# A change to a kernel

A Trainium2 kernel in raw Bass. Each change is traced through the code before it is run; then its result is given, and at the end why.

## The inputs

From the reference program:

~~~python
D_MODEL = 1024
BATCH = 1
SEQ = 256
DEPTH = 2
DEC_BATCH = 1
DEC_SEQ = 64
PAST_LEN = 512
CHUNK = 64
QBLOCK = 128
HEAD_DIM = 64
GROUP_WIDTH = D_MODEL // 4
N_GH = GROUP_WIDTH // HEAD_DIM
RMS_EPS = 1e-6
ROPE_THETA = 10000.0
LRU_WIDTH = GROUP_WIDTH
LRU_BLOCKS = N_GH
LRU_BLOCK = LRU_WIDTH // LRU_BLOCKS
CONV_W = 4
LRU_C = 8.0
MLA_HEADS = N_GH
MLA_Q_RANK = GROUP_WIDTH
MLA_KV_RANK = GROUP_WIDTH // 2
MLA_NOPE = HEAD_DIM
MLA_ROPE = HEAD_DIM // 2
MLA_V = HEAD_DIM
RET_HEADS = N_GH
RET_DK = HEAD_DIM
RET_DV = HEAD_DIM
MLSTM_HEADS = N_GH
MLSTM_DK = HEAD_DIM
MLSTM_DV = HEAD_DIM
FFN_HIDDEN = -(-8 * D_MODEL // (3 * 256)) * 256
IN_SIZES = (LRU_WIDTH, LRU_WIDTH,
            MLA_Q_RANK, MLA_KV_RANK, MLA_ROPE,
            RET_HEADS * RET_DK, RET_HEADS * RET_DK, RET_HEADS * RET_DV, RET_HEADS * RET_DV,
            MLSTM_HEADS * MLSTM_DK, MLSTM_HEADS * MLSTM_DK, MLSTM_HEADS * MLSTM_DV, MLSTM_HEADS * MLSTM_DV,
            2 * MLSTM_HEADS)
~~~

The reference program's inputs, by name, type and shape:

~~~text
x_prompt: float32 [1, 256, 1024]
x_sample: float32 [1, 64, 1024]
cache_mla_ckv: float32 [2, 1, 512, 128]
cache_mla_krope: float32 [2, 1, 512, 32]
state_lru_h: float32 [2, 1, 256]
state_lru_conv: float32 [2, 1, 3, 256]
state_ret: float32 [2, 1, 4, 64, 64]
state_mlstm_C: float32 [2, 1, 4, 64, 64]
state_mlstm_n: float32 [2, 1, 4, 64]
state_mlstm_m: float32 [2, 1, 4]
norm_mix: float32 [2, 1024]
w_in: float32 [2, 1024, 2984]
lru_conv_w: float32 [2, 4, 256]
lru_conv_b: float32 [2, 256]
lru_wa: float32 [2, 4, 64, 64]
lru_ba: float32 [2, 256]
lru_wx: float32 [2, 4, 64, 64]
lru_bx: float32 [2, 256]
lru_lambda: float32 [2, 256]
mla_q_norm: float32 [2, 256]
mla_wq_b: float32 [2, 256, 384]
mla_qn_norm: float32 [2, 64]
mla_qr_norm: float32 [2, 32]
mla_kv_norm: float32 [2, 128]
mla_kr_norm: float32 [2, 32]
mla_wkv_b: float32 [2, 128, 512]
mla_kn_norm: float32 [2, 64]
mlstm_b_if: float32 [2, 8]
out_norm: float32 [2, 1024]
w_out: float32 [2, 1024, 1024]
norm_ffn: float32 [2, 1024]
w_gu: float32 [2, 1024, 5632]
w_down: float32 [2, 2816, 1024]
~~~

## The kernel

This version passes the check below. Parts that the changes do not touch are left out, as marked.

~~~python
from contextlib import ExitStack
import numpy as np
import concourse.bass as bass
from concourse import mybir
ALU = mybir.AluOpType
ACT = mybir.ActivationFunctionType
AX = mybir.AxisListType
F32 = mybir.dt.float32
P = 128
D = 1024
KT = D // P
SEQ, DEC, PAST = 256, 64, 512
DEPTH = 2
T = SEQ + DEC
TP = 384
NT = TP // P
G = 256
H, HD = 4, 64
# ... lines 19 to 54 left out
def constants():
# ... lines 56 to 67 left out
    pos = np.concatenate([np.arange(SEQ), PAST + np.arange(DEC), np.zeros(TP - T)]).astype(np.float32)
# ... lines 69 to 167 left out
def build(nc, I, O):
    with ExitStack() as ctx:
# ... lines 170 to 184 left out
        hT = sb("hT", [P, KT, TP])
        mixT = sb("mixT", [P, KT, T])
# ... lines 187 to 231 left out
        qlT = view(bstart, 2 * TP).rearrange("p (k n) -> p k n", k=2)
        qls = view(bstart + 2 * TP, 2 * TP).rearrange("p (k n) -> p k n", k=2)
# ... lines 234 to 236 left out
        qT = view(bstart + 896, TP)
# ... lines 238 to 255 left out
        work = sb("work", [P, WORK])
# ... lines 257 to 265 left out
        kf = part(2, TP)
# ... lines 267 to 275 left out
        wt = part(2, 576)
# ... lines 277 to 284 left out
        h3 = mixT[:, :, :].rearrange("p k n -> p (k n)")[:, 0:3 * 4 * HT].rearrange("p (s k n) -> p s k n", s=3, k=4)
        xgm = mixT
        hp = mixT[:, :, :].rearrange("p k n -> p (k n)").rearrange("p (s k n) -> p s k n", s=4, k=4)
# ... lines 288 to 311 left out
        bsq = [wt[:, 0, 0:T], pr[:, 640:640 + T]]
        zsq = [x.rearrange("p (n c) -> p n c", n=NT) for x in (wt[:, 1, 0:NT * P], pr[:, 0:NT * P])]
        sst = sb("sst", [P, 2, 2, HD])
        ycm = work[:, ytm_at:ytm_at + 2 * T].rearrange("p (k n) -> p k n", k=2)
        ysm = dhf[:, 0:2 * T].rearrange("p (k n) -> p k n", k=2)
# ... lines 317 to 323 left out
        r1 = sb("r1", [H, TP])
        r2 = sb("r2", [H, T])
        r3 = sb("r3", [H, DEC + H])
        nm = sb("nm", [H, TP])
# ... lines 328 to 342 left out
        before = {}
# ... lines 344 to 371 left out
        def need(eng, name, l, n, k=None):
            assert per.setdefault(name, n) == n, name
            eng.wait_ge(sem(name), l * n + (n if k is None else k))
        def stepper(eng, chain):
            def step(ins, name=None, bank_read=None):
                if bank_read is not None:
                    use, l = bank_read
                    k = banks[use][0]
                    ins.then_inc(read[k], 1)
                    eng.wait_ge(read[k], l * nfill[k] + order[use])
                    return
                k = name or chain
                made[k] = made.get(k, 0) + 1
                ins.then_inc(sem(k), 1)
                eng.wait_ge(sem(k), made[k])
# ... lines 387 to 517 left out
        def _(pool):
# ... lines 519 to 589 left out
            for l in range(DEPTH):
# ... lines 591 to 627 left out
                for x, n, masked, val in ((kT, KTILES * P, 64, NEG), (qT, TP, 0, 1.0)):
# ... lines 629 to 688 left out
                if l + 1 < DEPTH:
                    wait_filled(pool, f"yc{NQ - 1}", l)
                    for t, val in ((qh[HD:P, 0::2, :], 0.0), (qh[0:HD, 1::2, :], 0.0), (kf[:, :, T:TP], 0.0),
                                   (wt[:, :, T:576], 0.0), (qg[:, :, DEC:P], 0.0), (vaug[:, :, :, HD:HD + 1], 1.0)):
# ... lines 693 to 695 left out
        def _(pe):
# ... lines 697 to 703 left out
            def turn_x(ks):
                pe.wait_ge(sem(f"x_loaded{ks[0] // (KT // 2)}"), 64 if ks[0] == 0 else 48)
                for k in ks:
# ... lines 707 to 733 left out
            def feature(use, l, name, c, m, right=hT, ks=range(KT)):
                if ks[0] == 0:
# ... lines 736 to 738 left out
                for k in ks:
# ... lines 740 to 745 left out
                if ks[-1] == KT - 1:
                    fill(ins, use)
            def pair_product(name, l, p, opens=False, closes=False):
# ... lines 749 to 756 left out
                for k in range(KT // 2):
# ... lines 758 to 762 left out
                    ins = mm(bank(use, at * HT, HT), left, right, start=(opens and k == 0), stop=(k == KT // 2 - 1),
                             skip_group_check=True)
                if closes:
                    fill(ins, use)
            def feature_pair(name, l):
# ... lines 768 to 771 left out
                def one(use, at, left, right, opens=False):
                    for k in range(KT // 2):
                        ins = mm(bank(use, at * HT, HT), left(k), right(k), start=(opens and k == 0),
                                 stop=(k == KT // 2 - 1), skip_group_check=True)
# ... lines 776 to 816 left out
            def value_tiles(which, l, p):
# ... lines 818 to 820 left out
                if which == "rv":
                    need(pe, "wt_pad", l, 1)
                for t in range(NT):
                    ins = nc.tensor.transpose(bank(u, t * P, P), wt[:, p, t * P:(t + 1) * P], ident)
# ... lines 825 to 841 left out
            def head_out(use, l, h, wready, e, state, cross):
                claim(pe, use, l)
                need(pe, wready, l, H, h + 1)
                w = wt[:, h % 2, :]
# ... lines 846 to 856 left out
            def column_pair(use):
                def both(c, n, left, right, start, stop):
                    base = banks[use][0] * 512 + c
                    for a in range(2):
                        ins = mm(flat[a * HD:(a + 1) * HD, base:base + n], left(a), right(a), start=start, stop=stop,
                                 skip_group_check=True)
                    return ins
                return both
            def pair_out(p, l):
# ... lines 866 to 874 left out
                both(0, 256, values(0), lambda a: wt[:, a, 0:256], True, False)
                both(128, 128, values(1), lambda a: wt[:, a, 256:384], False, True)
                both(256, DEC, values(2), lambda a: wt[:, a, 448:512], False, False)
# ... lines 878 to 883 left out
            def pair_mean(p, l):
                claim(pe, f"cm{p}", l)
                need(pe, "c_sq", l, 2, p + 1)
                fill(mm(bank(f"cm{p}", 0, T), C("headmean"), ysm[:, p, :], start=True, stop=True), f"cm{p}")
# ... lines 888 to 902 left out
            for l in range(DEPTH):
# ... lines 904 to 1060 left out
                    u = f"bp{h}"
                    claim(pe, u, l)
                    need(pe, "probs", l, H, h + 1)
                    for a in (0, 128, 256, 448, 512, 640, 768, 896):
                        dst = bank(u, 384 if a == 448 else a, 128)
                        ins = nc.tensor.transpose(dst, pr[:, a:a + P], ident)
                    fill(ins, u)
                def weigh_values(p):
                    u = f"bo{p}"
                    claim(pe, u, l)
                    need(pe, "pT", l, H, 2 * p + 2)
                    both = column_pair(u)
                    values = lambda i: lambda a: vb[:, i, 2 * p + a, :]
                    both(0, 256, values(0), lambda a: pTs[a][:, 0:256], True, False)
                    both(128, 128, values(1), lambda a: pTs[a][:, 256:384], False, False)
                    both(256, DEC, values(2), lambda a: pTs[a][:, 384:384 + DEC], False, False)
                    for i in range(4):
                        ins = both(256, DEC, values(3 + i), lambda a: pTs[a][:, 512 + i * P:512 + i * P + DEC], False, i == 3)
                    fill(ins, u)
                def head_mean(p):
                    u = f"bm{p}"
                    claim(pe, u, l)
                    need(pe, "b_sq", l, 2, p + 1)
                    mm(bank(u, 0, T), C("headmean"), bsq[p], start=True, stop=False, skip_group_check=True)
                    for n in range(NT):
                        w_ = P if n < 2 else DEC
                        ins = mm(bank(u, n * P, w_), zsq[p][:, n, :], ident[:, 0:w_], start=False, stop=True,
                                 skip_group_check=True)
                    fill(ins, u)
                turn_keys(0, "q")
                pair_product("rv", l, 6, closes=True)
                pair_product("rv", l, 5, opens=True)
                need(pe, "vb_ready", l, KTILES)
                pe.wait_ge(sem("b_out"), l + 1)
                chunk_scores(0)
                for h in range(H):
                    if h + 1 < H:
                        turn_keys(h + 1)
                    between(h)
                    turn_probs(h)
                    if h + 1 < H:
                        chunk_scores(h + 1)
                    else:
                        need(pe, "conv_done", l, 1)
                        for t in range(2):
                            for u, w in ((f"ga{t}", wa), (f"gx{t}_", wx)):
                                claim(pe, u, l)
                                fill(mm(bank(u, 0, AW), w[:, l, t, :], xc[:, t, :], start=True, stop=True), u)
                        pair_product("rg", l, 3, opens=True)
                        pair_product("rg", l, 4, closes=True)
                    if h == 0:
                        feature("lx0", l, "lx", 0, P, ks=range(0, 4))
                        turn_out("dT", l, ytm, "y_d")
                        feature("lx0", l, "lx", 0, P, ks=range(4, KT))
                weigh_values(1)
                key_tiles("rkt", l, "rk_ready", 2)
                need(pe, "rq_ready", l, 2)
                pair_scores("c", l, 0)
                def project(n, ks):
                    u = f"o{n}"
                    if ks[0] == 6:
                        claim(pe, u, l)
                    wait_chunk(pe, f"o{n // 2}", l)
                    w = chunk(f"o{n // 2}", l, 256)
# ... lines 1125 to 1132 stand in the diff
                pair_out(0, l)
                pair_scores("c", l, 1)
                feature("lg1", l, "lg", P, P)
                pair_mean(0, l)
                for n in range(3):
                    project(n, (6, 7))
                pair_out(1, l)
                project(3, (6, 7))
                for n in range(4):
                    project(n, (2, 3))
                pair_mean(1, l)
                project(4, (6, 7, 2, 3))
                need(pe, "h_sq", l, 1)
                for t in range(2):
# ... lines 1147 to 1160 stand in the diff
                    if p in (3, 5, 6, 7):
                        need(pe, "mixed", l, MADE, NPAIR + i + 1)
                    for k in range(n):
                        left = {1: w[:, k, 0, 0, :], 2: w[:, k, 1, 0, :], 3: sums[:, i % MSLOTS, 2, k, :],
                                4: w[:, k, 1, 1, :], 5: w[:, k, 0, 1, :], 6: sums[:, i % MSLOTS, 0, k, :],
                                7: sums[:, i % MSLOTS, 1, k, :]}[p]
                        ins = mm(bank(use, at * HT, HT), left, right(k), start=(opens and k == 0 and at == 0),
                                 stop=(closes and k == n - 1), skip_group_check=True)
                    return ins
                def first_units():
                    claim(pe, "ms2", l)
                    claim(pe, "fa0", l)
                    claim(pe, "fb0", l)
                    wait_chunk(pe, "f0", l)
                    w = chunk("f0", l, 256)
                    def squares_sum(k, n):
                        need(pe, "squared", l, 2 * KT, KT + k + 1)
                        return mm(bank("ms2", 0, T), C("ones"), hT[:, k, 0:T], start=(n == 0), stop=(n == 1))
                    def plain(use, q, k):
                        need(pe, "x_gained", l, KT, k + 1)
                        return mm(bank(use, 0, T), w[:, k, q * P:(q + 1) * P], xg[:, k, :], start=(k == 0), stop=(k == KT - 1))
                    for k in range(5):
                        plain("fa0", 0, k)
                    need(pe, "sq_seven", l, 1)
                    squares_sum(0, 0)
                    fill(squares_sum(KT - 1, 1), "ms2")
                    for k in range(5, KT):
                        ins = plain("fa0", 0, k)
                    fill(ins, "fa0")
                    for k in range(KT):
                        ins = plain("fb0", 1, k)
                    fill(ins, "fb0")
                def hidden_units(j):
                    wait_chunk(pe, f"f{j}", l)
                    fa, fb, fc = f"fa{j}", f"fb{j}", f"fc{j}"
                    def raw_h(jj, t):
                        def right(k):
                            if j == 1:
                                need(pe, "h_ready", l, 4, k + 1)
                            return hT[:, 2 * k + jj, t * HT:(t + 1) * HT]
                        return right
                    def h_sum(n, made_n):
                        def right(k):
                            if j == 1 and k == 0:
                                need(pe, "h_sums", l, 4, made_n)
                            return hT[:, 2 * k, HT:T] if n is None else h3[:, n, k, :]
                        return right
                    claim(pe, fa, l)
                    product(fa, l, j - 1, 1, raw_h(0, 0), True, True)
                    product(fa, l, j - 1, 2, raw_h(1, 0), True, True)
                    if j > 1:
                        fill(product(fa, l, j - 1, 6, h_sum(1, 3), True, True), fa)
                    else:
                        claim(pe, fc, l)
                        product(fc, l, j - 1, 3, raw_h(1, 1), True, True)
                    claim(pe, fb, l)
                    product(fb, l, j - 1, 5, h_sum(0, 1), True, True)
                    fill(product(fb, l, j - 1, 7, h_sum(None, 2), True, True), fb)
                    if j > 1:
                        claim(pe, fc, l)
                        product(fc, l, j - 1, 3, raw_h(1, 1), True, True)
                    else:
                        fill(product(fa, l, j - 1, 6, h_sum(1, 3), True, True), fa)
# ... lines 1224 to 1227 left out
                def turn_y(t, ks, b_, at, ready):
                    w = P if t < 2 else DEC
                    need(pe, "x_new", DEPTH - 1, 2 * KT, KT + ready)
                    for n, k in enumerate(ks):
# ... lines 1232 to 1297 left out
        def _(act):
# ... lines 1299 to 1338 left out
            for l in range(DEPTH):
# ... lines 1340 to 1485 left out
                def pair_squares(p):
                    wait_filled(act, f"cp{p}", l)
                    step(A(ysm[:, p, :], bank(f"cp{p}", 0, T), ACT.Square), "c_sq")
                def pair_rstd(p):
                    wait_filled(act, f"cm{p}", l)
                    rsqrt_(l, ysm[:, p, :], bank(f"cm{p}", 0, T), 1, name="c_rstd", use=f"cm{p}")
                def head_squares(p):
                    wait_filled(act, f"bo{p}", l)
                    z = small[:, 140 + 6 * p:146 + 6 * p].rearrange("p (a n) -> p n a", a=2)
                    step(A(zsq[p].rearrange("p n (a e) -> p n a e", a=2), z.unsqueeze(3).broadcast_to([P, NT, 2, HD]),
                           ACT.Square, scale=EPS ** 0.5))
                    step(A(bsq[p], bank(f"bo{p}", 0, T), ACT.Square), "b_sq")
                def head_rstd(p):
                    wait_filled(act, f"bm{p}", l)
                    step(A(bsq[p], bank(f"bm{p}", 0, T), ACT.Ln), bank_read=(f"bm{p}", l))
                    step(A(bsq[p], bsq[p], ACT.Exp, scale=-0.5), "b_rstd")
                keys_copy(0)
                wait_filled(act, f"do{H - 1}", l)
                keys_copy(1)
                exponentials(0)
                pair_first("rv")
                need(act, "yms_d", l, 1)
                rsqrt_(l, yst[:, 1, :], yst[:, 0, :], HD, name="yrstd_d")
                probs_copy(0)
                exponentials(1)
                conv_input(0)
                keys_copy(2)
                for p in range(2):
                    value_copy("rv", "c", p)
                probs_copy(1)
                exponentials(2)
                keys_copy(3)
                conv_input(1)
                head_squares(0)
                probs_copy(2)
                exponentials(3)
                head_rstd(0)
                probs_copy(3)
                pair_first("rg")
                need(act, "ri_arg", l, 4)
                sigmoid(ri[:, :, :, :].rearrange("p g k n -> p (g k n)"), one_c[:, :], "ri")
                wait_filled(act, "rkt", l)
                step(A(ktm[:, :, :].rearrange("p t n -> p (t n)"), bank("rkt", 0, NT * G), ACT.Copy), "ktm_c")
                now_read(act, "rkt")
                head_squares(1)
                fl = lambda x: x[:, :, :].rearrange("p k n -> p (k n)")
                need(act, "ay", l, 1)
                step(A(fl(aw), fl(ay), ACT.Exp), "aw")
                step(A(fl(an), fl(aw), ACT.Ln), "an")
                need(act, "rg_arg", l, 1)
                sigmoid(raw[:, 0:2, :].rearrange("p k n -> p (k n)"), one_c[:, :], "rg_sig")
                gelu_input(0)
                if l == 0:
                    act.wait_ge(sem("lam"), 2)
                for t in range(2):
                    step(A(aa[:, t, :], ri[:, 0, t, :], ACT.Exp, scale=c8[:, 2 * l + t:2 * l + t + 1]))
                head_rstd(1)
                pair_squares(0)
                need(act, "ln_args", l, 1)
                step(A(fl(ln3), fl(ln3), ACT.Ln), "ln_done")
                gelu_input(1)
                pair_rstd(0)
                need(act, "av", l, 1)
                step(A(fl(aw), fl(aw), ACT.Exp, scale=0.5), "au")
# ... lines 1550 to 1558 stand in the diff
                squares(l, 1)
                norm_stat("ms2", l)
                act.preload_act_table_set("silu_and_others")
                need(act, "arena_f", l, 1)
                def gate_silu(j):
                    need(act, "gate_in", l, FT, j + 1)
                    if j >= 2:
                        need(act, "gated", l, FT, j - 1)
                    step(A(ps[:, 6 + j % 2, 0:T], cb[:, j % 2, 0:T], ACT.Silu), "silu")
                for j in range(1, FT):
                    wait_filled(act, f"fa{j}", l)
                    step(A(p1c[:, j % 2, :], bank(f"fa{j}", 0, HT), ACT.Copy), "p1_copied")
                    gate_silu(j - 1)
                gate_silu(FT - 1)
                act.preload_act_table_set("natural_log_exp_and_others")
                for q in range(NQ):
                    if l == DEPTH - 1 and q == NQ - 1:
                        for t in range(2):
                            act.wait_ge(sem("y_turned"), t + 1)
                            step(A(yout[:, t, 0:512], ps[:, 6 + t, :], ACT.Copy), "y_out")
                        act.wait_ge(sem("y_turned"), 3)
                        step(A(yout[0:DEC, 2, 0:512], ps[0:DEC, 0, :], ACT.Copy), "y_out_s")
                        act.wait_ge(sem("y_turned"), 5)
                        step(A(yout[:, 0:2, 512:768], ps[:, 1, :].rearrange("p (t n) -> p t n", t=2), ACT.Copy), "y_out")
                        act.wait_ge(sem("y_turned"), 6)
                        step(A(yout[0:DEC, 2, 512:768], ps[0:DEC, 2, 0:256], ACT.Copy), "y_out_s")
                    if l + 1 < DEPTH and q == NQ - 1:
                        past_copy(l + 1)
                    wait_filled(act, f"ya{q}", l)
                    step(A(p1c[:, q % 2, :], bank(f"ya{q}", 0, HT), ACT.Copy), "p1_copied")
                    if q > 0 and l + 1 < DEPTH:
                        squares(l + 1, 0, range(2 * q - 2, 2 * q))
                        mix_gains(l + 1, range(2 * q - 2, 2 * q))
            act.wait_ge(sem("y_turned"), 7)
            step(A(yout[0:DEC, 2, 768:1024], ps[0:DEC, 0, 0:256], ACT.Copy), "y_out_s")
            act.wait_ge(sem("y_turned"), 9)
            step(A(yout[:, 0:2, 896:1024], ps[:, 1, 0:256].rearrange("p (t n) -> p t n", t=2), ACT.Copy), "y_out")
            act.dma_start(O["ys"][0, :, 768:1024], yout[0:DEC, 2, 768:1024]).then_inc(sem("y_written"), 16)
        @block.vector
        def _(dve):
            step = stepper(dve, "dve_chain")
            v = nc.vector
            step(v.memset(dmx[:, 0:P], 0.0), "set_up")
            step(v.memset(eps_c[:, :], EPS), "set_up")
            step(v.memset(one_c[:, :], 1.0), "set_up")
            step(v.memset(xtm[DEC:P, 2, :], 0.0), "x_cleared")
            step(v.memset(hT[:, :, T:TP], 0.0), "x_cleared")
            for t in (mift[:, :, :], kf[:, :, T:TP], wt[:, :, T:576], qg[:, :, DEC:P], r1[:, T:TP], nm[:, T:TP],
                      qh[:, :, :]):
                step(v.memset(t, 0.0))
            step(v.memset(vaug[:, :, :, HD:HD + 1], 1.0))
            for k in range(KT):
                dve.wait_ge(sem("pre_filled"), k + 1)
                step(v.tensor_copy(xT[:, k, :], ps[:, k, 0:T]), "x_turned")
            def normalise(l, gain):
                need(dve, "rstd", l, 2, 1)
                for k in range(KT):
                    step(v.scalar_tensor_tensor(out=hT[:, k, 0:T], in0=xT[:, k, :], scalar=col(gain, l * KT + k),
                                                in1=rstd[:, :], op0=ALU.mult, op1=ALU.mult), "normed")
            def rope_t(x, out, heads):
                c2 = C("cos_t").rearrange("p (t n) -> p t n", t=NT)
                sn = C("sin_t").rearrange("p (t n) -> p t n", t=NT)
                if heads:
                    c2 = c2.unsqueeze(2).broadcast_to([P, NT, H, 32])
# ... lines 1623 to 1638 left out
            def group_out(l, use, k0, gated_):
                wait_filled(dve, use, l)
                for p in range(2):
                    gain = col("out_norm", l * KT + k0 + p)
                    if gated_:
                        ins = v.scalar_tensor_tensor(out=mixT[:, k0 + p, :], in0=bank(use, p * 512, T), scalar=gain,
                                                     in1=gate[:, p, :], op0=ALU.mult, op1=ALU.mult)
                    else:
                        ins = v.tensor_scalar(mixT[:, k0 + p, :], bank(use, p * 512, T), gain, None, ALU.mult)
# ... lines 1648 to 1679 left out
            for l in range(DEPTH):
# ... lines 1681 to 1742 left out
                def latent_sum():
                    step(v.memset(qlT[:, :, T:TP], 0.0), "qlat")
                    step(v.memset(qls[:, 0, T:TP], 0.0))
# ... lines 1746 to 1829 left out
                    dve.wait_ge(sem("small_loaded"), 16 * len(SMALL[4::2]))
                    dve.wait_ge(sem("tables_loaded"), NTABLES)
                need(dve, "glb", l, 1)
                need(dve, "mq_ready", l, 4)
                for p in range(2):
                    step(v.tensor_tensor(qg[:, 2 * p:2 * p + 2, 0:DEC], qh[:, 2 * p:2 * p + 2, SEQ:T],
                                         glb[:, H + p * DEC:H + (p + 1) * DEC].unsqueeze(1).broadcast_to([P, 2, DEC]),
                                         ALU.mult), "qg_d" if p else None)
                wait_bank_read(dve, "rT", l)
                def tails(h, src, e):
                    end = src[:, 255::128].unsqueeze(2).broadcast_to([P, NT, e])
                    return v.tensor_tensor(vw[:, h % 2, :, 0:e], vaug[:, :, h, 0:e], end, ALU.mult)
                def decay_arg(h):
                    if h < 2:
                        dve.wait_ge(sem("tables_loaded"), NTABLES + 32 * (l + 1))
                    else:
                        dve.wait_ge(sem("latents_loaded"), 80 * (l + 1))
                    for a, q0, n in ((0, 0, 256), (256, 128, 128), (448, 256, 64)):
                        step(v.tensor_tensor(dmx[:, a:a + n], r2b[h][:, q0:q0 + n], C("negmask")[:, a:a + n], ALU.add),
                             "dmx" if a == 448 else None)
                def d_out(h):
                    d_values(h)
                    d_state(h)
                def d_values(h):
                    u = f"do{h}"
                    wait_filled(dve, u, l)
                    o = bank(u, 0, 195).rearrange("p (t e) -> p t e", t=NT)
                    rr = yst[:, 2, 0:3]
                    step(v.scalar_tensor_tensor(out=rr, in0=o[:, :, HD], scalar=-1.0, in1=em[:, :, h],
                                                op0=ALU.mult, op1=ALU.max))
                    step(v.tensor_tensor(rr, rr, o[:, :, HD], ALU.max))
                    step(v.reciprocal(rr, rr))
                    step(v.tensor_tensor(ytm[:, :, h, :], o[:, :, 0:HD], rr.unsqueeze(2).broadcast_to([P, NT, HD]), ALU.mult))
                def d_state(h):
                    u = f"do{h}"
                    gstate = l * NSTATE + h
                    if gstate >= 2:
                        dve.wait_ge(sem("state_out"), gstate - 1)
                    step(v.tensor_copy(sst[0:HD + 1, h % 2, 0, :], bank(u, 200, 64, HD + 1)))
                    step(v.scalar_tensor_tensor(out=sst[0:HD + 1, h % 2, 1, :], in0=csn[:, l, h, :], scalar=glb[0:HD + 1, h:h + 1],
                                                in1=bank(u, 264, 64, HD + 1), op0=ALU.mult, op1=ALU.add), "state_d")
                    now_read(dve, u)
                need(dve, "vaug_d", l, 2)
                decay_arg(0)
                def key_rows():
                    for i in range(KTILES):
                        src = krr[:, i, :] if i < 3 else pkr[:, l, i - 3, :]
                        step(v.tensor_copy(kb[:, i, :, HD:], src.unsqueeze(1).broadcast_to([P, H, ROPE])))
                    need(dve, "k_rstd", l, 1)
                    k28 = kb[:, :, :, :].rearrange("p k h e -> p (k h) e")
                    step(v.tensor_tensor(k28[:, :, 0:HD], k28[:, :, 0:HD],
                                         small[:, 100:128].unsqueeze(2).broadcast_to([P, 28, HD]), ALU.mult), "kb_ready")
                for h in range(H):
                    need(dve, "decay_d", l, H, h + 1)
                    wait_filled(dve, f"ds{h}", l)
                    for a, n in SCORE_PARTS:
                        step(v.tensor_tensor(wt[:, h % 2, a:a + n], bank(f"ds{h}", a, n), dh[:, h % 2, a:a + n], ALU.mult))
                    now_read(dve, f"ds{h}")
                    step(tails(h, dh[:, h % 2, :], HD + 1), "w_d")
                    if h + 1 < H:
                        decay_arg(h + 1)
                    if h == 0:
                        key_rows()
                    if h > 0:
# ... lines 1894 to 1900 stand in the diff
                    cr = C("cross").rearrange("p (k n) -> p k n", k=2)
                    for p in range(2):
                        step(v.tensor_tensor(qg[:, 2 * p:2 * p + 2, 0:DEC], qh[:, 2 * p:2 * p + 2, SEQ:T],
                                             cr[:, p, :].unsqueeze(1).broadcast_to([P, 2, DEC]), ALU.mult),
                             "qg_c" if p else None)
                def queries(h):
                    wait_filled(dve, f"bq{h}", l)
                    if h > 0:
                        wait_filled(dve, f"bs{h - 1}", l)
                    step(v.tensor_scalar(qT[0:QD, :], bank(f"bq{h}", 0, TP, QD), gq[0:QD, l:l + 1], None, ALU.mult), "qT")
                    now_read(dve, f"bq{h}")
                def maxima(h):
                    wait_filled(dve, f"bs{h}", l)
                    for n, (a, w_) in enumerate(((0, 128), (128, 256), (448, 576))):
                        step(v.tensor_reduce(small[:, 128 + 3 * h + n:129 + 3 * h + n], bank(f"bs{h}", a, w_), AX.X, ALU.max,
                                             negate=True), "probs_max" if n == 2 else None)
                def head_result(p):
                    if p == 0:
                        wait_filled(dve, "rgb", l)
                    need(dve, "b_rstd", l, 2, p + 1)
                    step(v.scalar_tensor_tensor(out=mixT[:, 2 + p, :], in0=bank(f"bo{p}", 0, T),
                                                scalar=col("out_norm", l * KT + 2 + p), in1=bsq[p],
                                                op0=ALU.mult, op1=ALU.mult), "mix1" if p else None)
                    now_read(dve, f"bo{p}")
                def convolve(k):
                    step(v.memset(xpad[:, k, 0:3], 0.0))
                    need(dve, "xpad", l, 2, k + 1)
                    wj = lambda j: col("conv_w", l * 8 + j * 2 + k)
                    step(v.tensor_scalar(xc[:, k, :], xpad[:, k, 0:AW], wj(0), col("conv_b", 2 * l + k), ALU.mult, ALU.add))
                    for j in range(1, CONV):
                        step(v.scalar_tensor_tensor(out=xc[:, k, :], in0=xpad[:, k, j:j + AW], scalar=wj(j), in1=xc[:, k, :],
                                                    op0=ALU.mult, op1=ALU.add), "conv_done" if (k == 1 and j == 3) else None)
                def gates_in(t):
                    for g_, u in enumerate((f"ga{t}", f"gx{t}_")):
                        wait_filled(dve, u, l)
                        step(v.tensor_scalar(ri[:, g_, t, :], bank(u, 0, AW), col(("ba", "bx")[g_], 2 * l + t), SIG_MIN,
# ... lines 1937 to 1942 stand in the diff
                maxima(0)
                queries(1)
                group_tail(l, "d", ytm, 0)
                pair_result("rv")
                group_tail2(l, "d", ytm, 0)
                maxima(1)
                need(dve, "gate_d", l, 1)
                group_out(l, "dT", 6, True)
                queries(2)
                maxima(2)
                queries(3)
                convolve(0)
                maxima(3)
# ... lines 1956 to 1967 stand in the diff
                         "ay" if t else None)
                dec = C("decay").rearrange("p (h n) -> p h n", h=H)
                need(dve, "vaug_c", l, 2)
                def c_pair(p):
                    u = f"cp{p}"
                    need(dve, "c_sq", l, 2, p + 1)
                    dve.wait_ge(sem("state_out"), l * NSTATE + H + p - 1)
                    step(v.tensor_copy(sst[:, p, 0, :], bank(u, 320, 64)))
                    step(v.scalar_tensor_tensor(out=sst[:, p, 1, :], in0=s0c[:, l, p, :],
                                                scalar=C("cross")[:, (p + 1) * DEC - 1:(p + 1) * DEC],
                                                in1=bank(u, 384, 64), op0=ALU.mult, op1=ALU.add), "state_c")
                    step(v.tensor_tensor(ycm[:, p, :], gate[:, p, :], bank(u, 0, T), ALU.mult))
                    now_read(dve, u)
                def weights_c(h):
                    step(tails(h, dec[:, h, :], HD))
                    wait_filled(dve, f"cs{h}", l)
                    for a, n in SCORE_PARTS:
                        step(v.tensor_tensor(wt[:, h % 2, a:a + n], bank(f"cs{h}", a, n), dec[:, h, a:a + n], ALU.mult),
                             "w_c" if a else None)
                    now_read(dve, f"cs{h}")
                fl = lambda x: x[:, :, :].rearrange("p k n -> p (k n)")
                fi = ri[:, 1, :, :].rearrange("p k n -> p (k n)")
                weights_c(0)
                weights_c(1)
                step(v.tensor_scalar(ln3[:, 2, :], fl(ay), -1.0, LN_MIN, ALU.mult, ALU.max))
                step(v.tensor_tensor(fi, fi, fl(xc), ALU.mult))
                need(dve, "aw", l, 1)
                step(v.tensor_scalar(ln3[:, 0, :], fl(aw), -1.0, 1.0, ALU.mult, ALU.add))
                step(v.tensor_scalar(ln3[:, 0, :], ln3[:, 0, :], LN_MIN, None, ALU.max))
                need(dve, "an", l, 1)
                step(v.tensor_scalar(ln3[:, 1, :], fl(an), -1.0, LN_MIN, ALU.mult, ALU.max), "ln_args")
                need(dve, "rg_sig", l, 1)
                for p in range(2):
                    step(v.scalar_tensor_tensor(out=gate[:, p, :], in0=gate[:, p, :], scalar=col("out_norm", l * KT + 4 + p),
                                                in1=raw[:, p, :], op0=ALU.mult, op1=ALU.mult))
                head_result(1)
                c_pair(0)
                weights_c(2)
                weights_c(3)
                dve.wait_ge(sem("b_out"), l + 1)
                need(dve, "ln_done", l, 1)
                step(v.tensor_tensor(fl(aw), ln3[:, 0, :], ln3[:, 1, :], ALU.subtract))
                step(v.tensor_tensor(fl(aw), fl(aw), ln3[:, 2, :], ALU.add), "av")
                step(v.memset(ah[:, :, SEQ:AS], 0.0))
                need(dve, "au", l, 1)
                step(v.tensor_tensor(fl(ay), fi, fl(aw), ALU.mult))
                for k in range(2):
                    need(dve, "lg", l, 2, k + 1)
                step(v.memset(lg[:, :, SEQ:AS], 0.0))
                step(v.tensor_tensor(fl(gg), fl(lg), fl(lg), ALU.mult))
                step(v.tensor_scalar(fl(gg), fl(gg), 0.044715, 1.0, ALU.mult, ALU.add))
                step(v.scalar_tensor_tensor(out=fl(gg), in0=fl(gg), scalar=GELU, in1=fl(lg), op0=ALU.mult, op1=ALU.mult))
                step(v.tensor_scalar(fl(gg), fl(gg), SIG_MIN, None, ALU.max), "gelu_arg")
                c_pair(1)
                for k in range(2):
                    step(v.tensor_tensor_scan(ah[:, k, 0:SEQ], aa[:, k, 0:SEQ], ay[:, k, 0:SEQ], 0.0, ALU.mult, ALU.add))
                    step(v.tensor_tensor_scan(ah[:, k, AS:AW], aa[:, k, AS:AW], ay[:, k, AS:AW], col("h0", 2 * l + k),
                                              ALU.mult, ALU.add), "lru_scanned" if k else None)
                need(dve, "gelu_sig", l, 1)
                step(v.tensor_tensor(fl(gg), fl(gg), fl(lg), ALU.mult))
# ... lines 2028 to 2040 stand in the diff
                    now_read(dve, f"o{n}")
                    if n > 1:
                        need(dve, "squared", l, 2 * KT, KT + n)
                        step(v.tensor_tensor(hT[:, 0, 0:T], hT[:, 0, 0:T], hT[:, n - 1, 0:T], ALU.add),
                             "sq_seven" if n == KT - 1 else None)
                need(dve, "rstd", l, 2, 2)
                for k in range(4):
                    step(v.tensor_tensor(hT[:, 2 * k:2 * k + 2, 0:T], xg[:, 2 * k:2 * k + 2, :],
                                         rstd[:, :].unsqueeze(1).broadcast_to([P, 2, T]), ALU.mult), "h_ready")
                dve.wait_ge(sem("a_out"), l + 1)
                now_made(dve, "arena_f")
                h_at = lambda j, t: hT[:, j::2, t * HT:(t + 1) * HT]
                step(v.tensor_tensor(h3[:, 0], h_at(0, 1), h_at(0, 0), ALU.subtract), "h_sums")
                step(v.tensor_tensor(h_at(0, 1), h_at(1, 1), h_at(0, 1), ALU.subtract), "h_sums")
                step(v.tensor_tensor(h3[:, 1], h_at(1, 1), h3[:, 0], ALU.subtract), "h_sums")
                step(v.tensor_tensor(h3[:, 2], h_at(1, 0), h3[:, 1], ALU.subtract), "h_sums")
                def first_gate_up():
                    c = cb[:, 0, :]
                    wait_filled(dve, "fa0", l)
                    step(v.tensor_tensor(c[:, 0:T], bank("fa0", 0, T), rstd[:, :], ALU.mult), "gate_in")
                    now_read(dve, "fa0")
                    wait_filled(dve, "fb0", l)
                    step(v.tensor_tensor(c[:, T:2 * T], bank("fb0", 0, T), rstd[:, :], ALU.mult), bank_read=("fb0", l))
                def gate_up(j):
                    fa, fb, fc = f"fa{j}", f"fb{j}", f"fc{j}"
                    c = cb[:, j % 2, :]
                    p1 = p1c[:, j % 2, :]
                    need(dve, "p1_copied", l, P1S, NPAIR + j)
                    step(v.tensor_tensor(u2, p1, bank(fa, HT, HT), ALU.add))
                    step(v.tensor_tensor(c[:, 0:HT], p1, bank(fa, 2 * HT, HT), ALU.add), bank_read=(fa, l))
                    wait_filled(dve, fb, l)
                    step(v.tensor_tensor(u34.rearrange("p (t n) -> p t n", t=2),
                                         bank(fb, 0, T).rearrange("p (t n) -> p t n", t=2),
                                         u2.unsqueeze(1).broadcast_to([P, 2, HT]), ALU.add))
                    step(v.tensor_tensor(c[:, 3 * HT:4 * HT], u34[:, HT:T], bank(fb, 0, HT), ALU.add), bank_read=(fb, l))
                    wait_filled(dve, fc, l)
                    step(v.tensor_tensor(c[:, HT:3 * HT], u34, bank(fc, 0, T), ALU.add), "gate_in")
                    now_read(dve, fc)
                def gated(j):
                    c = cb[:, j % 2, :]
                    need(dve, "silu", l, FT, j + 1)
                    step(v.tensor_tensor(aT[:, j, :], ps[:, 6 + j % 2, 0:T], c[:, T:2 * T], ALU.mult), "gated")
                    if j % 2 == 1:
                        k = j // 2
                        a11, a12, a21, a22 = (aT[:, 2 * k + jj, t * HT:(t + 1) * HT] for jj in range(2) for t in range(2))
                        t1, t2, t4 = (a3[:, k, n, :] for n in range(3))
                        step(v.tensor_tensor(t1, a12, a11, ALU.subtract))
                        step(v.tensor_tensor(a12, a22, a12, ALU.subtract))
                        step(v.tensor_tensor(t2, a22, t1, ALU.subtract))
                        step(v.tensor_tensor(t4, a21, t2, ALU.subtract), "hidden")
                for j in range(FT + 1):
                    if j == 0:
                        first_gate_up()
                    elif j < FT:
                        gate_up(j)
                    if j > 0:
                        gated(j - 1)
                for q in range(NQ):
                    ya, yb, yc = f"ya{q}", f"yb{q}", f"yc{q}"
                    p1 = p1c[:, q % 2, :]
                    x11, x22 = xT[:, 2 * q, 0:HT], xT[:, 2 * q + 1, HT:T]
                    mid = xT[:, 2 * q:2 * q + 2, :].rearrange("p k n -> p (k n)")[:, HT:3 * HT]
                    need(dve, "p1_copied", l, P1S, NPAIR + FT + q)
# ... lines 2104 to 2164 left out
~~~

## The check

Each version is built for the chip and then run in the instruction-level simulator with its race detector on. The run must end, and the outputs must be finite and agree with the reference within bounds. A version can fail by a data race, a semaphore race, a deadlock, NaN or inf, wrong values, a read of memory that it has not written, or a refusal by the build. The simulator fills memory that was never written with NaN and refuses most reads of bytes that still belong to an earlier tile.

## Change 1, to the kernel above

~~~diff
--- before.py
+++ after.py
@@ -1125,8 +1125,8 @@
                     for k in ks:
                         need(pe, f"mix{k // 2}", l, 1)
                         ins = mm(bank(u, 0, T), w[:, k, (n % 2) * P:(n % 2 + 1) * P], mixT[:, k, :],
-                                 start=(k == 6), stop=(k == 5), skip_group_check=True)
-                    if ks[-1] == 5:
+                                 start=(k == 6), stop=(k == 1), skip_group_check=True)
+                    if ks[-1] == 1:
                         fill(ins, u)
                 feature("lg0", l, "lg", 0, P)
                 head_mean(1)
@@ -1147,14 +1147,12 @@
                     claim(pe, f"am{t}", l)
                     fill(mm(bank(f"am{t}", 0, AW), C("headmean"), an[:, t, :], start=True, stop=True), f"am{t}")
                 project(5, (6, 7, 2, 3))
-                for n in range(2):
+                for n in range(6):
+                    project(n, (4, 5))
+                for n in range(6):
                     project(n, (0, 1))
-                for n in range(2):
-                    project(n, (4, 5))
-                for n in range(2, 6):
-                    project(n, (0, 1, 4, 5))
                 for n in range(6, KT):
-                    project(n, (6, 7, 2, 3, 0, 1, 4, 5))
+                    project(n, (6, 7, 2, 3, 4, 5, 0, 1))
                 def product(use, l, i, p, right, opens, closes):
                     w, n = quarters(MIX_CHUNKS[i], l)
                     at = {1: 0, 2: 2, 6: 1, 5: 0, 7: 1, 3: 0, 4: 1}[p]
@@ -1550,9 +1548,9 @@
                 pair_squares(1)
                 need(act, "gelu_arg", l, 1)
                 sigmoid(fl(gg), one_c[:, :], "gelu_sig")
-                pair_rstd(1)
                 need(act, "lru_scanned", l, 1)
                 step(A(fl(an), fl(ah), ACT.Square), "h_sq")
+                pair_rstd(1)
                 for t in range(2):
                     wait_filled(act, f"am{t}", l)
                     rsqrt_(l, aw[:, t, :], bank(f"am{t}", 0, AW), 1, name="a_rstd", use=f"am{t}")
@@ -1894,7 +1892,6 @@
                         d_out(h - 1)
                 if l == 0:
                     lam_log1p(0)
-                d_values(H - 1)
                 step(v.memset(wt[:, :, T:TP], 0.0), "wt_pad")
                 def carry_c():
                     need(dve, "rq_ready", l, 2)
@@ -1937,6 +1934,7 @@
                                              ALU.add, ALU.max), "ri_arg")
                         now_read(dve, u)
                 queries(0)
+                d_values(H - 1)
                 d_state(H - 1)
                 if l == 0:
                     lam_log1p(1)
@@ -1956,12 +1954,12 @@
                 convolve(1)
                 head_result(0)
                 now_made(dve, "lru_x_in")
-                carry_c()
                 gates_in(0)
                 gates_in(1)
                 pair_result("rg")
                 step(v.tensor_scalar(raw[:, 0:2, :].rearrange("p k n -> p (k n)"), pair_out["rg"], SIG_MIN, None, ALU.max),
                      "rg_arg")
+                carry_c()
                 need(dve, "ri", l, 1)
                 for t in range(2):
                     step(v.tensor_scalar(ay[:, t, :], ri[:, 0, t, :], c16[:, 2 * l + t:2 * l + t + 1], -41.5, ALU.mult, ALU.max),
@@ -2028,13 +2026,13 @@
                 for k in range(2):
                     step(v.scalar_tensor_tensor(out=gg[:, k, :], in0=gg[:, k, :], scalar=col("out_norm", l * KT + k),
                                                 in1=ah[:, k, :], op0=ALU.mult, op1=ALU.mult))
+                need(dve, "c_rstd", l, 2)
+                step(v.tensor_tensor(mixT[:, 4:6, :], ycm[:, :, :], ysm[:, :, :], ALU.mult), "mix2")
                 for k in range(2):
                     need(dve, "a_rstd", l, 2, k + 1)
                     step(v.tensor_tensor(mixT[:, k, 0:SEQ], gg[:, k, 0:SEQ], aw[:, k, 0:SEQ], ALU.mult))
                     step(v.tensor_tensor(mixT[:, k, SEQ:T], gg[:, k, AS:AW], aw[:, k, AS:AW], ALU.mult),
                          "mix0" if k else None)
-                need(dve, "c_rstd", l, 2)
-                step(v.tensor_tensor(mixT[:, 4:6, :], ycm[:, :, :], ysm[:, :, :], ALU.mult), "mix2")
                 for n in range(KT):
                     wait_filled(dve, f"o{n}", l)
                     step(v.tensor_tensor(xT[:, n, :], xT[:, n, :], bank(f"o{n}", 0, T), ALU.add), "x_new")
~~~

### Trace

1. The hunks in diff order.
   - PE `project`: `stop` and `fill` move from k=5 to k=1.
   - PE order: projects 0..5 take (4,5) and then (0,1); projects 6 and 7 take (6,7,2,3,4,5,0,1).
   - ACT: `pair_rstd(1)` moves behind the `h_sq` step (banks `cm1`, `am*`; buffers `ysm`, `an`).
   - DVE: `d_values(H - 1)` leaves its place before `step(v.memset(wt[:, :, T:TP], 0.0), "wt_pad")` and lands after `queries(0)`.
   - DVE: `carry_c()` moves behind `rg_arg` (`qg`).
   - DVE: the `mix2` product moves ahead of the `mix0` products (`mixT`).

2. Projection bookkeeping.
   - For n=0 the k order is 6,7,2,3,4,5,0,1. The single `start` is at k=6, and `stop` and `fill` are at k=1.
   - n=3 and n=5 get the same sequence; n=7 gets it in one call. `ks[0] == 6` still claims once each, and `ks[-1] == 1` fills once each.
   - Fills come in order 0..7, as the DVE loop over `o{n}` consumes them. This place is sound.

3. Do the mix waits form a cycle with the new order? PE needs `mix2` first and `mix0` second. DVE makes `mix2` after `c_rstd` reaches its second count, then `mix0` after `a_rstd`. ACT issues `h_sq`, then `pair_rstd(1)`, then the two `a_rstd`. `cm1` is filled by `pair_mean(1)`, issued on PE before `need(pe, "h_sq", l, 1)`. `h_sq` needs `lru_scanned`, which DVE makes before its `c_rstd` wait. If `am{t}` claims a bank that `cm1` used, ACT's read depends only on fills already issued. No cycle appears.

4. `carry_c` writes `qg[.., 0:DEC]` for the C group and waits on `rq_ready`. Ahead of it now stand `gates_in` and `pair_result("rg")`. On PE, the `ga`/`gx` matmuls and `pair_product("rg", ..., closes=True)` precede `weigh_values(1)` and `pair_scores("c", ...)`, so they do not stand behind a C-group use of `qg`. The body of `pair_scores` is left out; on the printed lines the move only delays `qg_c`.

5. The removed call carried a wait. `d_values(h)` begins with `wait_filled(dve, u, l)` for `do{h}`, so for h=3 DVE used to wait until PE had filled `do3`. Who reads `wt` before that fill? `head_out` has `need(pe, wready, l, H, h + 1)` and `w = wt[:, h % 2, :]`; for h=3 this is slot 1.

6. DVE trips by hand.
   - h=0 writes `wt[:, 0, ...]`, and `tails` posts `w_d` to 1. No `d_out` runs.
   - h=1 writes slot 1, then `d_out(0)` waits for `do0`.
   - h=2 writes slot 0, then `d_out(1)` waits for `do1`, which frees slot 1.
   - h=3 writes slot 1, posts `w_d` 4, then `d_out(2)` waits for `do2` only.
   - Next comes `lam_log1p(0)` when l is 0, and nothing when l is 1. Then the memset of `wt[:, 0:2, 320:384]` is issued.

7. Does that memset touch bytes that `do3` reads? T=320 and TP=384. `decay_arg` lays out its parts at 0 (256 wide), 256 (128 wide, queries 128..255) and 448 (64 wide). `pair_out` uses the same layout with `wt[:, a, 256:384]`. Columns 320..383 of slot 1 thus carry the head-3 weights for queries 192..255. The exact matmul lines of `head_out` are left out, but its `w` is this slot and the weights written for it use this layout.

8. Could another wait order the memset behind `head_out(3)`? In the steps from the head-3 weights to the memset the stepper waits only on DVE's own increments. `do2` filled says nothing of the later `do3` matmuls. `state_out` in `d_state(2)` concerns an earlier state's store. `queries(0)` waits for `bq0`, but it stands after the memset. In layer 1 no `lam_log1p` intervenes. The Trainium skill's architecture page says that engines run in parallel and meet only through semaphores, so PE reading `wt[:, 1, 320:384]` and DVE zeroing it are unordered.

9. In time, PE is released by `w_d`=4 while DVE spends several steps in `d_out(2)`; the values may survive in a given schedule. A race detector judges the missing order. `need(pe, "wt_pad", l, 1)` protects the later `rv` transposes from the memset, not the earlier weights from it.

10. The relocated `d_values(3)` still precedes `d_state(3)` with its `now_read`, so bank `do3` is held until read, and `ytm` is complete before `group_tail`. That part closes.

11. The reorderings in steps 2 to 4 appear sound. The dropped `do3` wait ahead of the `wt` padding leaves a write-after-read hazard in both layers, unordered on every schedule. The expected first failure is a data race on `wt` between the DVE memset and PE's head-3 matmuls.

Verdict before the run: it fails with a data race (chance of passing: 6 in 100).

### Result

The version failed with a data race.

~~~text
RaceCondition: Single-core race (core 0)
WRITE(work) without proper synchronization with prior op READ(work) which is PE instruction #333, but this WRITE is only synchronized with PE instructions through #315.
Prior Instruction I-2002 :  PE Matmult out=[dt.float32@ps_set+3649:[[4096, 128], [1, 65]]] in=[dt.float32@work_set+4551:[[10770, 128], [1, 65]], dt.float32@work_set+7884:[[10770, 128], [1, 128]]] start_tensor_calc=False stop_tensor_calc=True tile_size=(128, 128) tile_position=(0, 0) 
Current Instruction I-7783 : DVE Memset wait:S[dve_chain]>=94 out=[dt.float32@work_set+7372:[[10770, 128], [576, 2], [1, 64]]] mode=Const constant=0  update:S[wt_pad]++1
~~~

## Trying a fix

Steps 5 to 8 found it: DVE's `wt_pad` memset (work 7372, step 576) overwrites PE #333's slot-1 read at 7884, 128 wide, while ordered only through PE #315. A `do3` wait before the memset restores the order, leaving `d_values(H - 1)` moved.

~~~diff
--- before.py
+++ after.py
@@ -1893,4 +1893,5 @@
                 if l == 0:
                     lam_log1p(0)
+                wait_filled(dve, f"do{H - 1}", l)
                 step(v.memset(wt[:, :, T:TP], 0.0), "wt_pad")
                 def carry_c():
~~~

The added wait stands where `d_values(H - 1)` used to wait, so the memset again follows the head-3 matmuls in both layers and no new cycle is expected there. The later wait inside `d_values` repeats an already reached count, as `maxima` and `queries` do for `bs{h}`. The remaining risk is a second fault in the moved `carry_c`, `pair_rstd(1)` or `mix2`, hidden behind this first race; the printed lines show none. Chance of passing: 84 in 100.

The patched version failed with a data race.

~~~text
RaceCondition: Single-core race (core 0)
WRITE(work) without proper synchronization with prior op READ(work) which is Pool instruction #102, but this WRITE is only synchronized with Pool instructions through #95.
Prior Instruction I-565 :  PL TensorTensor wait:S[pool_chain]>=33 out=[dt.float32@work_set:[[10770, 64], [1, 320]]] in=[dt.float32@work_set+2048:[[10770, 64], [1, 320]], dt.float32@work_set+5516:[[10770, 64], [1, 320]]] op=AluOpType.add  update:S[pool_chain]++1
Current Instruction I-7950 : DVE TensorScalarPtr out=[dt.float32@work_set+2048:[[10770, 128], [1, 640]]] in=[dt.float32@work_set+4876:[[10770, 128], [1, 640]], -43] op0=AluOpType.max reverse0=False op1=AluOpType.bypass reverse1=False apply_transpose=False is_tensor_scalar_addr=False is_scalar_tensor_tensor=False is_tensor_tensor_scan=False negate_second_output=False  update:S[rg_arg]++1
~~~

### A second try, on top of the first

The first race no longer shows; one that it hid now does. DVE's `rg_arg` step writes `raw` at work 2048, 640 wide, where Pool #102 reads 320 columns on 64 partitions; DVE is ordered through Pool #95 only. Step 4 called moving `carry_c` a mere delay of `qg_c`, but the call opens with `need(dve, "rq_ready", l, 2)`. Moving it behind `rg_arg` took that wait from ahead of the write. The Pool lines are left out; #102 is likely part of the work that `rq_ready` closes. A repair needs that wait before the write. Placed before `gates_in(0)`, it also restores the order for the `ri` writes and `pair_result("rg")`, the same slip's other places, while the `qg` products stay moved.

~~~diff
--- before.py
+++ after.py
@@ -1956,4 +1956,5 @@
                 head_result(0)
                 now_made(dve, "lru_x_in")
+                need(dve, "rq_ready", l, 2)
                 gates_in(0)
                 gates_in(1)
~~~

The wait returns to the place where `carry_c` had it, with the same count of 2 per layer, so DVE's order against Pool there is what the passing kernel had, and no new cycle should arise. `carry_c` then repeats a wait already met. What remains is the chance of a third hidden fault, in the moved `pair_rstd(1)` or the earlier `mix2`, where a left-out line may have relied on the old order. Chance of passing: 82 in 100.

The patched version passed the check.

The run confirms that the two waits together remove both races; the patched version was not run on a chip. The `do3` wait cures the first. For the second, the link from the Pool read to `rq_ready` was a guess at left-out lines; the pass with only that wait added bears it out. That `ri` and `pair_result("rg")` share "the same slip" is not shown: directly before `rg_arg` was the nearer place. Both waits stand as early as before, so of the two moved calls that held them only the work behind the waits stays late.

## Why change 1 failed

A buffer may be overwritten only behind a wait that covers the other engine's last read of it. Before the change, `wait_filled` inside `d_values(H - 1)` did this for the `wt` padding, and `need` inside `carry_c` for the `rg_arg` write, though neither guarded buffer is named in its call.

A chip could be harmed (not run): the architecture page says unsynced concurrent access to the same memory is a real hazard, and zeros could replace weights of queries 192 to 255.

The trace in hindsight. The forecast of the first failure was right, and steps 5 to 8 decided it. Step 7 took the read from the `pair_out` layout because the matmul lines of `head_out` are left out, and the message settles that. Step 8 could speak only for layer 1 about `lam_log1p`, whose body is left out.

Step 11 was wrong to call the move in step 4 sound. Step 4 was wrong that the move only delays `qg_c`: it looked at `qg` alone and did not ask which later writes the `rq_ready` wait in `carry_c` had ordered; the first try's run showed one. The moves in steps 2 and 3 stand unchanged in the patched version, which passed, but no run tested them alone.

To carry over. When a call that contains a semaphore wait is moved later on an engine, list the reads and writes it used to precede and now follows, and check for each that another wait still orders it behind the other engines' earlier conflicting accesses: in SBUF those to the same bytes, a write behind their reads and writes, a read behind their writes; in PSUM all of theirs, reads included, to the same bank and quadrant. Do this for every such call, even when its own writes are safe.
